# SSD and linear attention mixers, then attention block with MLP

A Trainium2 kernel in Tile, and a series of changes to it. Each change is traced through the code, then its result is given.

The kernel keeps the residual stream transposed in `kb.hT` and runs an SSD mixer, a gated linear attention mixer and a `Block` of latent attention, convolution, cross-attention and MLP. Most projections load weights by DMA on the sync queue (mostly through `load_w`), split them on ScalarE and VectorE into high and low F32R parts (`split`), and accumulate with `mm3` on TensorE in an "mm" PSUM tile, which an `emit` callback or, in `out_steps`, an add into `kb.hT` evacuates. Most projections are written as generators, so one can be advanced step by step between the matmuls of another part; `cross` does this with `fill` and `other(n)` while `by_hand` fixes the TensorE order. Semaphores follow from the recorded reads and writes of tiles, and a tile waits for a slot of its tag until an earlier tile's last accessor is done.

## The kernel

This version passes the check below. Parts that the changes do not touch are left out, as marked.

~~~python
import math
import numpy as np
from contextlib import ExitStack, contextmanager
from itertools import chain
import concourse.bass as bass
import concourse.tile as tile
from concourse import mybir
from concourse.masks import make_identity
from concourse._compat import with_exitstack
F32 = mybir.dt.float32
F32R = mybir.dt.float32r
I32 = mybir.dt.int32
U32 = mybir.dt.uint32
AF = mybir.ActivationFunctionType
ALU = mybir.AluOpType
PSUM = bass.MemoryType.PSUM
DRAM = bass.MemoryType.DRAM
P = 128
S = 512
NT = 4
D = 1024
KD = 8
EPS = 1e-6
BIG = 1.0e30
EARLY = 60
SPLIT = 20
WSP = 4
PMM = 3
class Cols:
    def __init__(self, kb, items):
# ... lines 31 to 37 left out
        self.cols = kb.const.tile([P, nt * P], F32, name="cols")
# ... lines 39 to 47 left out
    def load(self):
        nc, kb = self.kb.nc, self.kb
        assert len(self.todo) <= NT
        raw = kb.act.tile([P, NT, P], F32, tag="sq", name="colraw", bufs=2)
# ... lines 52 to 54 left out
        for t, parts in enumerate(self.todo):
            used = max(o + m for o, m, _ in parts)
            ps = kb.psc.tile([P, P], F32, tag="sa", name="colps")
# ... lines 58 to 62 left out
class PsumTags:
    def __init__(self, pool, **banks):
        self.pool, self.banks = pool, banks
    def tile(self, shape, dtype, tag, name):
        return self.pool.tile(shape, dtype, tag=tag, name=name, bufs=self.banks[tag])
class KB:
    def __init__(self, ctx, tc, I, out):
        self.tc, self.nc, self.I, self.out = tc, tc.nc, I, out
        nc = self.nc
        pool = lambda name, bufs, **k: ctx.enter_context(tc.tile_pool(name=name, bufs=bufs, **k))
# ... lines 73 to 78 left out
        self.ident = self.const.tile([P, P], F32, name="ident")
        make_identity(nc, self.ident)
        self.ones = self.const.tile([P, P], F32, name="ones")
        nc.gpsimd.memset(self.ones, 1.0)
        self.mhalf = self.const.tile([P, 8], F32, name="mhalf")
        nc.gpsimd.memset(self.mhalf, -0.5)
        self.hT = self.const.tile([P, KD, S], F32, name="hT")
        self.uh = self.const.tile([P, KD, S], F32R, name="uh")
        self.ul = self.const.tile([P, KD, S], F32R, name="ul")
    def small_banks(self, ctx, name, **banks):
        self.psc = PsumTags(ctx.enter_context(self.tc.tile_pool(name=name, bufs=1, space=PSUM)), **banks)
    def by_hand(self):
        return self.tc.manual_schedule(engines={self.nc.tensor.engine})
    @contextmanager
    def later(self, n):
# ... lines 94 to 96 left out
    def load_w(self, src, k):
        raw = self.wraw.tile([P, 2048], F32, tag="w", name="wraw")
        n = src.shape[1]
        v = raw[:, : k * n].rearrange("p (k n) -> p k n", n=n)
        with self.tc.high_priority(offset=EARLY):
            self.nc.sync.dma_start(v, src.rearrange("(k p) n -> p k n", p=P))
        return v
    def split(self, v):
        nc = self.nc
        k, n = v.shape[1], v.shape[2]
        hi = self.wsp.tile([P, 1024], F32R, tag="wh", name="whi")[:, : k * n].rearrange("p (k n) -> p k n", n=n)
        lo = self.wsp.tile([P, 1024], F32R, tag="wl", name="wlo")[:, : k * n].rearrange("p (k n) -> p k n", n=n)
        with self.tc.high_priority(offset=SPLIT):
            nc.scalar.copy(hi, v)
            nc.vector.tensor_tensor(out=lo, in0=v, in1=hi.bitcast(F32), op=ALU.subtract)
        return hi, lo
    def mm3(self, out, ah, al, bh, bl, start, stop):
        nc = self.nc
# ... lines 115 to 117 left out
    def drain(self, steps):
        for _ in steps:
            pass
    def chan(self, *a, **k):
        self.drain(self.chan_steps(*a, **k))
    def chan_steps(self, W, c0, m, emit, xh=None, xl=None, k=KD):
        xh = self.uh if xh is None else xh
        xl = self.ul if xl is None else xl
        n = xh.shape[2]
        per = 2048 // (k * P)
        for i0 in range(0, m, per):
            g = min(per, m - i0)
            raw = self.load_w(W[:, c0 + i0 * P : c0 + (i0 + g) * P], k)
            step = max(1, 1024 // (k * P))
            for j0 in range(0, g, step):
                gg = min(step, g - j0)
                hi, lo = self.split(raw[:, :, j0 * P : (j0 + gg) * P])
                for j in range(gg):
                    ps = self.pmm.tile([P, S], F32, tag="mm", name="mmps")
                    for kk in range(k):
                        self.mm3(ps[:, :n], hi[:, kk, j * P : (j + 1) * P], lo[:, kk, j * P : (j + 1) * P],
                                 xh[:, kk, :], xl[:, kk, :], kk == 0, kk == k - 1)
                        if kk == k - 1:
                            emit(i0 + j0 + j, ps[:, :n])
                        yield
    def tok(self, *a, **k):
        self.drain(self.tok_steps(*a, **k))
    def tok_steps(self, W, c0, emit, xh=None, xl=None, k=KD, width=256):
# ... lines 146 to 153 left out
        for t in range(nt):
            ps = self.pmm.tile([P, S], F32, tag="mm", name="mmps")
            for kk in range(k):
# ... lines 157 to 161 left out
                yield
    def hilo(self, hi, lo, src, scale):
        nc = self.nc
        nc.scalar.activation(hi, src, AF.Copy, scale=scale) if not isinstance(scale, float) or scale != 1.0 else nc.scalar.copy(hi, src)
        if isinstance(scale, float) and scale == 1.0:
            nc.vector.tensor_tensor(out=lo, in0=src, in1=hi.bitcast(F32), op=ALU.subtract)
        else:
            nc.vector.scalar_tensor_tensor(out=lo, in0=src, scalar=scale, in1=hi.bitcast(F32),
                                           op0=ALU.mult, op1=ALU.subtract)
    def sums(self, acc):
        nc = self.nc
        n = acc.shape[1] // P
        ps = self.psc.tile([P, NT, 2], F32, tag="sa", name="stps")
        for j in range(n):
            nc.tensor.matmul(ps[:, j, 0:1], lhsT=acc[:, j * P : (j + 1) * P], rhs=self.ones[:, 0:1], start=True, stop=True)
        return ps[:, :n, 0]
    def power(self, dst, src):
        self.nc.gpsimd.tensor_tensor(out=dst, in0=src, in1=self.mhalf[:, : src.shape[1]], op=ALU.pow)
    def rstd_from_sums(self, acc, width, name):
# ... lines 181 to 183 left out
        ms = self.act.tile([P, n], F32, tag="ms", name="ms", bufs=2)
        nc.vector.tensor_scalar(out=ms, in0=sm, scalar1=1.0 / width, scalar2=EPS, op0=ALU.mult, op1=ALU.add)
        rs = self.const.tile([P, n], F32, name=name)
        self.power(rs, ms)
        return rs
    def row_bcast(self, rs, dst):
        nc = self.nc
        n = rs.shape[1]
        ps = self.psc.tile([P, S], F32, tag="sa", name="rbps")
# ... lines 193 to 196 left out
    def squares(self, src, acc, first, scale=1.0):
# ... lines 198 to 200 left out
        else:
            sq = self.act.tile([P, S], F32, tag="sq", name="sq", bufs=2)
            nc.scalar.activation(sq, src, AF.Square, scale=scale)
            nc.vector.tensor_tensor(out=acc, in0=acc, in1=sq, op=ALU.add)
    def norm(self, gname, name):
        acc = self.act.tile([P, S], F32, tag="nacc", name="nacc", bufs=2)
        for k in range(KD):
            self.squares(self.hT[:, k, :], acc, k == 0)
            self.hilo(self.uh[:, k, :], self.ul[:, k, :], self.hT[:, k, :], self.cols(gname, k))
        rs = self.rstd_from_sums(acc, D, name)
        R = self.const.tile([P, S], F32, tag="R", name="R")
        self.row_bcast(rs, R)
        rh = self.const.tile([P, NT], F32, name=name + "h")
        self.nc.vector.tensor_scalar(out=rh, in0=rs, scalar1=0.5, scalar2=None, op0=ALU.mult)
        return rs, rh, R
    def load_x(self, x, gain, xtile):
        nc = self.nc
        xr = x.rearrange("(t p) d -> t p d", p=P)
        st = self.const.tile([P, 3, NT], F32, name="xstat")
        xt, g = [], []
        row = [self.act.tile([1, S], F32, tag="nacc", name="xgain", bufs=2) for _ in range(2)]
# ... lines 222 to 227 left out
        for q in range(2):
            ps = self.psc.tile([P, S], F32, tag="sa", name="xgps")
# ... lines 230 to 237 left out
        for t in range(NT):
            ts = slice(t * P, (t + 1) * P)
            for q in range(2):
                qs = slice(q * S, (q + 1) * S)
                b = self.act.tile([P, S], F32, tag="nacc", name="xs", bufs=2)
                nc.vector.scalar_tensor_tensor(out=b, in0=xt[t][:, qs], scalar=st[:, 2, t : t + 1], in1=g[q],
                                               op0=ALU.mult, op1=ALU.mult)
                ps = self.psc.tile([P, 4, P], F32, tag="sb", name="xps")
# ... lines 246 to 251 left out
    def load_h(self):
        nc, xt = self.nc, self.xt
        for t in range(NT):
            for q in range(2):
                ps = self.psc.tile([P, 4, P], F32, tag="sb", name="xps")
                for k in range(4):
                    nc.tensor.transpose(ps[:, k, :], xt[t][:, (4 * q + k) * P : (4 * q + k + 1) * P], self.ident)
                nc.scalar.copy(self.hT[:, 4 * q : 4 * q + 4, t * P : (t + 1) * P], ps)
    def out_proj(self, *a, **k):
        self.drain(self.out_steps(*a, **k))
    def out_steps(self, W, r0, parts, m0=0, m1=KD, ahead=1):
        nc = self.nc
        ks = [(h, l, i) for h, l in parts for i in range(h.shape[1])]
        k = len(ks)
        per = 2048 // (k * P)
        per = min(per, m1 - m0)
        step = min(per, 1024 // (k * P))
        split, raw = {}, {}
        def weights(m):
            i0, j0 = (m - m0) // per, (m - m0) // step
            if i0 not in raw:
                c = m0 + i0 * per
                raw[i0] = self.load_w(W[r0 : r0 + k * P, c * P : (c + per) * P], k)
            if j0 not in split:
                o = (j0 * step - i0 * per) * P
                split[j0] = self.split(raw[i0][:, :, o : o + step * P])
            j = (m - m0) % step
            return (w[:, :, j * P : (j + 1) * P] for w in split[j0])
        groups = [range(m0, m0 + ahead)] + [range(m, m + 1) for m in range(m0 + ahead, m1)]
        for ms in groups:
            tiles = {}
            for kk, (yh, yl, i) in enumerate(ks):
                for m in ms:
                    hi, lo = weights(m)
                    if kk == 0:
                        tiles[m] = self.pmm.tile([P, S], F32, tag="mm", name="ops")
                    self.mm3(tiles[m], hi[:, kk, :], lo[:, kk, :], yh[:, i, :], yl[:, i, :], kk == 0, kk == k - 1)
                    if kk == k - 1:
                        nc.vector.tensor_tensor(out=self.hT[:, m, :], in0=tiles[m], in1=self.hT[:, m, :], op=ALU.add)
                    yield
def rope_tables(kb, tmp):
# ... lines 293 to 323 left out
    kb.sin = kb.const.tile(shp, F32, name="rsin")
    kb.cos = kb.const.tile(shp, F32, name="rcos")
# ... lines 326 to 331 left out
class SSD:
    G = 8
    def __init__(self, kb):
        self.kb = kb
        self.nc = kb.nc
        I = kb.I
        self.W = I["ssd_w_in"][0]
        self.Wo = I["ssd_w_out"][0]
    def prepare(self, ctx):
        kb, nc, I = self.kb, self.nc, self.kb.I
        kb.small_banks(ctx, "ssdp", sa=2, sb=3)
        pool = lambda name, bufs, **k: ctx.enter_context(kb.tc.tile_pool(name=name, bufs=bufs, **k))
# ... lines 344 to 346 left out
        kb.load_x(I["x"][0], I["ssd_norm"][0],
                  lambda t: self.p2.tile([P, D], F32, tag="zs" if t < 2 else "xtok", name="xt"))
    def constants(self):
# ... lines 350 to 352 left out
        self.cw = c.tile([P, n], F32, name="cw")
# ... lines 354 to 356 left out
        kb.gg = kb.const.tile([P, KD], F32, name="gg")
        nc.vector.tensor_tensor(out=kb.gg, in0=kb.cols.cols[:, a : a + KD], in1=kb.cols.cols[:, b : b + KD], op=ALU.mult)
    def steps(self):
        kb, nc, I = self.kb, self.nc, self.kb.I
        c = self.p1
        rows = c.tile([P, 2, 64], F32, name="hb")
        nc.scalar.dma_start(rows[:, 0, :], I["ssd_dt_bias"][0].rearrange("d h -> (d h)").partition_broadcast(P))
        nc.scalar.dma_start(rows[:, 1, :], I["ssd_a_log"][0].rearrange("d h -> (d h)").partition_broadcast(P))
        self.dbc = c.tile([P, 32], F32, name="dbc")
        nc.scalar.dma_start(self.dbc, I["ssd_d"][0].partition_broadcast(P))
        tri = c.tile([P, 4, P], F32, tag="e1", name="tri", bufs=2)
# ... lines 368 to 371 left out
        raw = kb.wraw.tile([P, KD, 64], F32, tag="w", name="dtraw")
        nc.sync.dma_start(raw, self.W[:, 6144:6208].rearrange("(k p) n -> p k n", p=P))
        hi, lo = kb.split(raw)
        ps = kb.pmm.tile([64, S], F32, tag="mm", name="dtps")
        for k in range(KD):
            kb.mm3(ps, hi[:, k, :], lo[:, k, :], kb.uh[:, k, :], kb.ul[:, k, :], k == 0, k == KD - 1)
        xc = c.tile([64, S], F32, tag="cbs", name="xc")
        nc.scalar.copy(xc, ps)
        pt = kb.psc.tile([P, NT, 64], F32, tag="sb", name="dtt")
        for j in range(NT):
            nc.tensor.transpose(pt[:, j, :], xc[:, j * P : (j + 1) * P], kb.ident[:64, :64])
        wk = c.tile([P, 6, NT * 64], F32, tag="sa", name="stw")
# ... lines 384 to 401 left out
        pc = kb.psc.tile([64, NT, P], F32, tag="sb", name="cumc")
# ... lines 403 to 406 left out
        cum = c.tile([64, NT, P], F32, tag="cbs", name="cum")
        nc.scalar.copy(cum, pc)
        self.cumd = kb.dram.tile([64, S], F32, name="cumd")
# ... lines 410 to 412 left out
        for i in range(2):
            ps = kb.psc.tile([P, NT, 64], F32, tag="sb", name="cumt")
# ... lines 415 to 417 left out
        pe = kb.psc.tile([P, NT, 64], F32, tag="sb", name="etps")
        nc.tensor.matmul(pe, lhsT=kb.ones, rhs=r3(la), start=True, stop=True)
        self.nlb, self.ec, self.wt, self.et = (c.tile([P, NT, 64], F32, name=nm) for nm in ("nlb", "ec", "wt", "etb"))
# ... lines 421 to 427 left out
    def conv(self, ct, ps, acc):
        kb, nc = self.kb, self.nc
        w = lambda j: self.cw[:, j * 32 + ct : j * 32 + ct + 1]
        xp = self.p2.tile([P, S + 4], F32, tag="xp", name="xp")
# ... lines 432 to 440 left out
    def project_xbc(self, g):
        kb, nc = self.kb, self.nc
        outs = {}
        def xbc(key, ct):
            def f(i, ps):
                o = self.p2.tile([P, S], F32, tag=f"xc{key}{i}", name=f"xc{key}", bufs=1 if key == "x" else 2)
# ... lines 447 to 453 left out
    def transposes(self, st):
        kb, nc = self.kb, self.nc
        xt = st["xt"] = self.p2.tile([P, NT, 256], F32, tag="xtok", name="xtok")
        bt = st["bt"] = self.p2.tile([P, NT, P], F32, tag="btok", name="btok", bufs=1)
        for src, dst in ((st["B"], bt), (st["x"][0], xt[:, :, 0:P]), (st["x"][1], xt[:, :, P:])):
            ps = kb.psc.tile([P, NT, P], F32, tag="sa", name="xtp")
# ... lines 460 to 462 left out
    def project_z(self, st):
        kb, nc = self.kb, self.nc
        zs = st["zs"] = self.p2.tile([P, NT, 256], F32, tag="zs", name="zs")
        def z(t, ps):
            th = self.p2.tile([P, 256], F32, tag="zth", name="zth")
# ... lines 468 to 470 left out
    def decays(self, st):
# ... lines 472 to 474 left out
        for h in range(4):
            es = []
            for d in range(2):
                row = 32 * d + h0 + h
                e = self.p1.tile([P, NT, P], F32, tag=f"e{d}", name="e", bufs=5 if d == 0 else 2)
# ... lines 480 to 488 left out
    def scan_a(self, st):
# ... lines 490 to 493 left out
        cb = kb.psc.tile([P, NT, P], F32, tag="sa", name="cbps")
        for c in range(NT):
            nc.tensor.matmul(cb[:, c, :], lhsT=B[:, c * P : (c + 1) * P], rhs=C[:, c * P : (c + 1) * P], start=True, stop=True)
        cbs = self.p1.tile([P, NT, P], F32, tag="cbs", name="cbs")
        nc.scalar.copy(cbs, cb)
        sa = st["sa"] = self.p1.tile([P, NT, S], F32, tag="sa", name="sa")
        def delta(c, d0, d1):
            xw = self.p2.tile([P, 2, 4, 64], F32, tag="xw", name="xw", bufs=1)
# ... lines 502 to 505 left out
            ps = kb.psc.tile([P, 2, 256], F32, tag="sa", name="dsps")
            nc.tensor.matmul(ps[:, d0:d1, :], lhsT=bt[:, c, :], rhs=xw[:, d0:d1], start=True, stop=True)
            return ps
        def carry(dst, src, d, c, ps):
            e = self.et[:, c, 32 * d + h0 : 32 * d + h0 + 4].unsqueeze(2).to_broadcast([P, 4, 64])
            nc.vector.tensor_tensor(out=h4(dst), in0=h4(src), in1=e, op=ALU.mult)
            nc.vector.tensor_tensor(out=dst, in0=ps, in1=dst, op=ALU.add)
        L = lambda c: sa[:, c, 0:256]
# ... lines 514 to 526 left out
    def scan_b(self, st):
# ... lines 528 to 531 left out
        ss = self.p2.tile([P, NT], F32, tag="ss", name="ss")
# ... lines 533 to 535 left out
        for c in range(NT):
            xd = self.p2.tile([P, 256], F32, tag="xd", name="xdsk")
# ... lines 538 to 540 left out
            cs = kb.psc.tile([P, 2, 256], F32, tag="sa" if end else "sb", name="csps")
            nc.tensor.matmul(cs[:, d0:d1, :], lhsT=C[:, c * P : (c + 1) * P],
                             rhs=sa[:, c, :].rearrange("p (d n) -> p d n", d=2)[:, d0:d1, :], start=True, stop=True)
            ti = self.p2.tile([P, 2, 256], F32, tag="ti", name="ti")
# ... lines 545 to 551 left out
            yp = kb.psc.tile([P, 256], F32, tag="sb", name="yps")
# ... lines 553 to 560 left out
    def scan_c(self, st):
        kb, nc = self.kb, self.nc
        g, ss, yg = st["g"], st["ss"], st["zs"]
        rv = self.p2.tile([P, NT], F32, tag="rv", name="rv")
# ... lines 565 to 568 left out
        yh = self.p2.tile([P, 2, S], F32R, tag="yh", name="yh", bufs=3)
        yl = self.p2.tile([P, 2, S], F32R, tag="yl", name="yl", bufs=3)
        for i in range(2):
            ps = kb.psc.tile([P, S], F32, tag="sb", name="ytp")
# ... lines 573 to 603 left out
class GLA:
# ... lines 605 to 609 left out
    def prepare(self, ctx):
        kb, nc, I = self.kb, self.nc, self.kb.I
        kb.small_banks(ctx, "glap", sa=2, sb=3)
        pool = lambda name, bufs, **k: ctx.enter_context(kb.tc.tile_pool(name=name, bufs=bufs, **k))
# ... lines 614 to 616 left out
        self.wg = c.tile([32, 2, S], F32, name="wg")
# ... lines 618 to 620 left out
        self.w2 = c.tile([P, P], F32, name="w2")
        nc.vector.tensor_scalar(out=self.w2, in0=kb.ident, scalar1=1.0, scalar2=None, op0=ALU.add)
        self.low = c.tile([P, P], F32, name="low")
# ... lines 624 to 627 left out
        with kb.later(1000):
            rope_tables(kb, c.tile([P, 8, NT, 16], F32, tag="att", name="rope"))
        raw = kb.wraw.tile([P, KD, 32], F32, tag="w", name="glraw")
        nc.sync.dma_start(raw, self.W[:, 5120:5152].rearrange("(k p) n -> p k n", p=P))
        hi, lo = kb.split(raw)
        ps = kb.pmm.tile([32, S], F32, tag="mm", name="glps")
        for k in range(KD):
            kb.mm3(ps, hi[:, k, :], lo[:, k, :], kb.uh[:, k, :], kb.ul[:, k, :], k == 0, k == KD - 1)
        self.gl = c.tile([32, S], F32, name="gl")
        nc.vector.tensor_copy(self.gl, ps)
        nc.gpsimd.tensor_tensor(out=self.gl, in0=self.gl, in1=self.R[:32], op=ALU.mult)
    def gates(self, h):
        kb, nc = self.kb, self.nc
        v3 = lambda a: a.rearrange("p (c l) -> p c l", l=P)
        cms, ws = [], []
        e = self.p1.tile([P, 2, S], F32, tag="lge", name="lge")
        pss = []
        for d in range(2):
            b = kb.cols("gla_b_gate", 4 * d + h)
            ps = kb.psc.tile([P, S], F32, tag="sa", name="lgps")
            nc.tensor.matmul(ps, lhsT=self.wg[:, d, h * P : (h + 1) * P], rhs=self.gl, start=True, stop=True)
            nc.scalar.activation(e[:, d, :], ps, AF.Abs, bias=b)
            pss.append(ps)
        nc.scalar.activation(e, e, AF.Exp, scale=-1.0)
        nc.scalar.activation(e, e, AF.Ln, bias=1.0)
        for d in range(2):
            b = kb.cols("gla_b_gate", 4 * d + h)
            lg = self.p1.tile([P, S], F32, tag="lg", name="lg", bufs=1)
            nc.vector.tensor_scalar(out=lg, in0=pss[d], scalar1=b, scalar2=0.0, op0=ALU.add, op1=ALU.min)
            nc.vector.tensor_tensor(out=lg, in0=lg, in1=e[:, d, :], op=ALU.subtract)
            cm = self.p1.tile([P, S], F32, tag=f"cm{d}", name="cm")
            for c in range(NT):
                nc.vector.tensor_tensor_scan(out=v3(cm)[:, c, :], data0=kb.ones, data1=v3(lg)[:, c, :], initial=0.0,
                                             op0=ALU.mult, op1=ALU.add)
            sm = self.p2.tile([P, 3, NT], F32, tag=f"sm{d}", name="sm")
            tot, mid, w = sm[:, 0, :], sm[:, 1, :], sm[:, 2, :]
            nc.vector.tensor_copy(tot, v3(cm)[:, :, P - 1])
            if d == 1:
                nc.vector.tensor_tensor(out=cm, in0=lg, in1=cm, op=ALU.subtract)
                nc.vector.tensor_tensor(out=v3(cm), in0=v3(cm), in1=tot.unsqueeze(2).to_broadcast([P, NT, P]), op=ALU.add)
            nc.vector.tensor_copy(mid, v3(cm)[:, :, 63 if d == 0 else 64])
            nc.vector.tensor_tensor(out=v3(cm), in0=v3(cm), in1=mid.unsqueeze(2).to_broadcast([P, NT, P]), op=ALU.subtract)
            nc.vector.tensor_tensor(out=tot, in0=tot, in1=mid, op=ALU.subtract)
            o, n = (slice(0, 3), slice(1, 4)) if d == 0 else (slice(1, 4), slice(0, 3))
            nc.vector.tensor_tensor(out=w[:, o], in0=tot[:, o], in1=mid[:, n], op=ALU.add)
            nc.scalar.activation(w[:, o], w[:, o], AF.Exp, scale=1.0 / 16)
            cms.append(cm)
            ws.append(w)
        return cms, ws
    def project(self, h):
        kb, nc = self.kb, self.nc
        q = self.p1.tile([P, S], F32, tag="q", name="q")
        k = self.p1.tile([P, S], F32, tag="k", name="k")
# ... lines 681 to 692 left out
        for d in range(2):
            for src, sc, dst, nm in ((q, 1.0 / 16, qg, "qg"), (k, -1.0 / 16, kg, "kg")):
                t = self.p1.tile([P, S], F32, tag=f"{nm}{d}", name=nm)
# ... lines 696 to 698 left out
        v = self.p2.tile([P, NT, S], F32, tag="v", name="v")
# ... lines 700 to 704 left out
        for d in range(2):
            values(d)
            ps = kb.psc.tile([P, NT, P], F32, tag="sa", name="ktp")
# ... lines 708 to 710 left out
            t = self.p1.tile([P, NT, P], F32, tag=f"kt{d}", name="kt")
# ... lines 712 to 714 left out
    def project_z(self, st):
        kb, nc = self.kb, self.nc
        h = st["h"]
        zs = self.p1.tile([P, NT, S], F32, tag="zs", name="zs")
        for j in range(2):
            def zf(t, ps, j=j):
                th = self.p2.tile([P, 256], F32, tag="zth", name="zth")
# ... lines 722 to 726 left out
    def scan_a(self, st):
# ... lines 728 to 730 left out
        for d in range(2):
            ps = kb.psc.tile([P, NT, P], F32, tag="sa", name="atp")
# ... lines 733 to 736 left out
        att = self.p1.tile([P, NT, P], F32, tag="att", name="att")
# ... lines 738 to 740 left out
        T = [{}, {}]
        for i in range(3):
            for d in range(2):
                c, n = (i, i + 1) if d == 0 else (3 - i, 2 - i)
                ps = kb.psc.tile([P, S], F32, tag="sa", name="dsp")
                nc.tensor.matmul(ps, lhsT=kt[d][:, c, :], rhs=v[:, c, :], start=True, stop=True)
                t = self.p1.tile([P, S], F32, tag=f"T{d}{n}", name="T")
# ... lines 748 to 755 left out
    def scan_b(self, st):
        kb, nc = self.kb, self.nc
        qg, v, zs, att, T = (st[n] for n in ("qg", "v", "zs", "att", "T"))
        yg = self.p1.tile([P, NT, S], F32, tag="yg", name="yg")
        for c in range(NT):
            cs = slice(c * P, (c + 1) * P)
            ps = kb.psc.tile([P, S], F32, tag="sb", name="op")
# ... lines 763 to 766 left out
            ss = self.p2.tile([P, 2], F32, tag="ss", name="ss")
            sq = self.p1.tile([P, S], F32, tag="lge", name="sqo")
# ... lines 769 to 775 left out
    def scan_c(self, st):
        kb, nc, yg = self.kb, self.nc, st["yg"]
        outs = []
        for i2 in range(2):
            yh = self.p2.tile([P, 2, S], F32R, tag="yh", name="yh", bufs=2)
            yl = self.p2.tile([P, 2, S], F32R, tag="yl", name="yl", bufs=2)
            for i in range(2):
                ps = kb.psc.tile([P, S], F32, tag="sb", name="ytp")
# ... lines 784 to 789 left out
    def run(self):
        kb = self.kb
        with ExitStack() as ctx:
            self.prepare(ctx)
            for h in range(4):
# ... lines 795 to 798 left out
                if h > 0:
                    kb.out_proj(self.Wo, (h - 1) * 512, parts, 0, cut)
                self.scan_b(st)
                if h == 3:
                    kb.out_proj(self.Wo, (h - 1) * 512, parts, cut, KD)
                parts = self.scan_c(st)
            kb.out_proj(self.Wo, 3 * 512, parts)
NEG = -3.0e38
NG0 = 6
NG1 = 8
NG2 = 2
class Stack:
    def __init__(self, tiles):
        self.tiles = tiles
        self.shape = (P, len(tiles), S)
    def __getitem__(self, at):
        p, k, c = at
        return self.tiles[k][p, c]
class Block:
    def __init__(self, kb):
# ... lines 819 to 821 left out
    def prepare(self, ctx):
        kb, nc, I = self.kb, self.nc, self.kb.I
        kb.small_banks(ctx, "blkp", sa=2, sb=2, so=1)
        pool = lambda name, bufs, **k: ctx.enter_context(kb.tc.tile_pool(name=name, bufs=bufs, **k))
        self.pool = pool
        self.p1 = pool("blkP", 1)
        self.cb = self.p1.tile([P, P], F32, name="cbias")
# ... lines 829 to 831 left out
    def enter(self):
        kb, nc = self.kb, self.nc
        acc = [kb.act.tile([P, S], F32, tag="nacc", name="nacc", bufs=2) for _ in range(2)]
# ... lines 835 to 839 left out
        st = kb.const.tile([P, 4, NT], F32, name="enst")
# ... lines 841 to 848 left out
        self.R = kb.const.tile([P, S], F32, tag="R", name="R")
        kb.row_bcast(r2, self.R)
        R1 = kb.act.tile([P, S], F32, tag="nacc", name="R1", bufs=2)
# ... lines 852 to 856 left out
    def memory(self):
        kb, nc, I = self.kb, self.nc, self.kb.I
        ss = self.pb.tile([P, 4], F32, name="mss")
        self.mh = self.pb.tile([P, KD, 256], F32R, tag="ch", name="mh")
        self.ml = self.pb.tile([P, KD, 256], F32R, tag="cl", name="ml")
        self.xk = self.pb.tile([P, 4, 256], F32, name="xk")
        self.xv = self.pb.tile([P, 2, S], F32, name="xv")
        mt = kb.wraw.tile([P, 2, D], F32, tag="w", name="memt")
        nc.sync.dma_start(mt, I["mem_2"][0].rearrange("(t p) d -> p t d", p=P))
        for t in range(2):
            nc.scalar.activation(self.xv, mt[:, t, :].rearrange("p (k n) -> p k n", n=S), AF.Square, accum_out=ss[:, t : t + 1])
        nc.vector.tensor_scalar(out=ss[:, 0:2], in0=ss[:, 0:2], scalar1=1.0 / D, scalar2=EPS, op0=ALU.mult, op1=ALU.add)
        kb.power(ss[:, 2:4], ss[:, 0:2])
        for t in range(2):
            nc.vector.tensor_scalar(out=mt[:, t, :], in0=mt[:, t, :], scalar1=ss[:, 2 + t : 3 + t], scalar2=None, op0=ALU.mult)
        for k in range(KD):
            ps = kb.psc.tile([P, 256], F32, tag="sa", name="mtp")
            for t in range(2):
                nc.tensor.transpose(ps[:, t * P : (t + 1) * P], mt[:, t, k * P : (k + 1) * P], kb.ident)
            kb.hilo(self.mh[:, k, :], self.ml[:, k, :], ps, kb.cols("norm_mem", k))
    def memory_keys(self):
        kb, nc = self.kb, self.nc
        kb.chan(kb.I["w_xkv_2"][0], 0, 4, lambda i, ps: nc.scalar.copy(self.xk[:, i, :], ps), xh=self.mh, xl=self.ml)
    def memory_values(self, j):
        kb, nc = self.kb, self.nc
        return kb.tok_steps(kb.I["w_xkv_2"][0], 512 + 256 * j,
                            lambda t, ps: nc.scalar.copy(self.xv[:, t, 256 * j : 256 * (j + 1)], ps), xh=self.mh, xl=self.ml)
    def conv_in(self, j):
        kb, nc, W = self.kb, self.nc, self.W
        z = (self.p1 if j < 3 else self.pb).tile([P, 30 + S], F32, tag="zp", name="zp", bufs=2)
        def fa(i, ps):
            nc.gpsimd.memset(z[:, 0:30], 0.0)
            nc.vector.tensor_tensor(out=z[:, 30:], in0=ps, in1=self.R, op=ALU.mult)
        def fg(i, ps):
            if j < 1:
                g = self.pa.tile([P, S], F32, tag="PT", name="cg", bufs=2)
            elif j < 3:
                g = kb.act.tile([P, S], F32, tag="nacc", name="cg", bufs=2)
            else:
                g = self.pb.tile([P, S], F32, tag="cg", name="cg")
            nc.vector.tensor_tensor(out=g, in0=ps, in1=self.R, op=ALU.mult)
            nc.scalar.activation(g, g, AF.Tanh, scale=0.5)
            nc.vector.scalar_tensor_tensor(out=z[:, 30:], in0=g, scalar=1.0, in1=z[:, 30:], op0=ALU.add, op1=ALU.mult)
            self.conv_tile(j, z)
        yield from kb.chan_steps(W, 128 * j, 1, fa)
        yield from kb.chan_steps(W, 512 + 128 * j, 1, fg)
    def project(self):
        kb, nc, I, W = self.kb, self.nc, self.kb.I, self.W
        self.cq = self.pa.tile([P, 3, S], F32, tag="kt", name="cq")
        self.ckv = self.pa.tile([P, 2, S], F32, tag="vt", name="ckv")
# ... lines 907 to 910 left out
        raw = kb.wraw.tile([P, KD, 32], F32, tag="w", name="krraw")
        nc.sync.dma_start(raw, W[:, 1664:1696].rearrange("(k p) n -> p k n", p=P))
        hi, lo = kb.split(raw)
        ps = kb.pmm.tile([32, S], F32, tag="mm", name="krps")
        for k in range(KD):
            kb.mm3(ps, hi[:, k, :], lo[:, k, :], kb.uh[:, k, :], kb.ul[:, k, :], k == 0, k == KD - 1)
        self.kr = self.pa.tile([32, S], F32, tag="PT", name="kr", bufs=2)
        nc.vector.tensor_tensor(out=self.kr, in0=ps, in1=self.R[:32], op=ALU.mult)
    def gates(self, i0, n):
        kb, nc = self.kb, self.nc
        def f(i, ps):
            if i0 + i < NG1:
                g = self.p1.tile([P, S], F32, tag="gt", name="gt", bufs=NG1)
            else:
                g = self.pb.tile([P, S], F32, tag="gt", name="gt", bufs=16 - NG1)
            nc.vector.tensor_tensor(out=g, in0=ps, in1=self.R, op=ALU.mult)
            nc.scalar.activation(g, g, AF.Tanh, scale=0.5)
            self.gt[(i0 + i + 8) % 16] = g
        return kb.chan_steps(self.W, 1696 + P * ((i0 + 8) % 16), n, f)
    def conv_tile(self, j, z):
        kb, nc = self.kb, self.nc
        if j == 0:
            a = kb.cols.at["conv_w_2"]
            self.cw = self.p1.tile([P, 124], F32, name="cw2")
            nc.vector.tensor_scalar(out=self.cw, in0=kb.cols.cols[:, a : a + 124], scalar1=0.5, scalar2=None, op0=ALU.mult)
            self.ca = {}
        acc = self.ca[j] = (self.p1 if j < 3 else self.pb).tile([P, S], F32, name=f"cacc{j}")
        w = lambda i: self.cw[:, 4 * i + j : 4 * i + j + 1]
        nc.scalar.activation(acc, z[:, 30:], AF.Identity, scale=w(30), bias=kb.cols("conv_b_2", j))
        for i in range(30):
            with kb.later(1500):
                nc.vector.scalar_tensor_tensor(out=acc, in0=z[:, i : i + S], scalar=w(i), in1=acc, op0=ALU.mult, op1=ALU.add)
    def conv_norm(self):
        kb, nc = self.kb, self.nc
        sm = self.pb.tile([P, S], F32, tag="cg", name="csum")
        nc.gpsimd.tensor_tensor(out=sm, in0=self.ca[0], in1=self.ca[1], op=ALU.add)
        for j in (2, 3):
            nc.gpsimd.tensor_tensor(out=sm, in0=sm, in1=self.ca[j], op=ALU.add)
        ps = kb.psc.tile([P, S], F32, tag="sa", name="cmps")
        nc.tensor.matmul(ps, lhsT=kb.ones, rhs=sm, start=True, stop=True)
        acc = kb.act.tile([P, S], F32, tag="nacc", name="nacc", bufs=2)
        for j in range(4):
            c = self.ca[j]
            nc.vector.scalar_tensor_tensor(out=c, in0=ps, scalar=-1.0 / 512, in1=c, op0=ALU.mult, op1=ALU.add)
            kb.squares(c, acc, j == 0)
        rs = kb.rstd_from_sums(acc, 512, "rs_ln")
        R = self.pb.tile([P, S], F32, tag="cg", name="Rln")
        kb.row_bcast(rs, R)
        gb = self.p1.tile([P, 8], F32, name="lngb")
        a, b = kb.cols.at["ln_g"], kb.cols.at["ln_b"]
        nc.vector.tensor_scalar(out=gb[:, 0:4], in0=kb.cols.cols[:, a : a + 4], scalar1=0.5, scalar2=None, op0=ALU.mult)
        nc.vector.tensor_scalar(out=gb[:, 4:8], in0=kb.cols.cols[:, b : b + 4], scalar1=0.5, scalar2=None, op0=ALU.mult)
        self.ch = self.pb.tile([P, 4, S], F32R, tag="ch", name="ch")
        self.cl = self.pb.tile([P, 4, S], F32R, tag="cl", name="cl")
        for j in range(4):
            c = self.ca[j]
            nc.vector.tensor_tensor(out=c, in0=c, in1=R, op=ALU.mult)
            th = self.pb.tile([P, S], F32, tag="zp", name="lnth", bufs=2)
            nc.scalar.activation(th, c, AF.Tanh, scale=gb[:, j : j + 1], bias=gb[:, 4 + j : 5 + j])
            nc.scalar.activation(c, c, AF.Identity, scale=gb[:, j : j + 1], bias=gb[:, 4 + j : 5 + j])
            nc.vector.scalar_tensor_tensor(out=c, in0=th, scalar=1.0, in1=c, op0=ALU.add, op1=ALU.mult)
            kb.hilo(self.ch[:, j, :], self.cl[:, j, :], c, 1.0)
    def latents(self):
        kb, nc, I = self.kb, self.nc, self.kb.I
        def prep(src, n, gname, name, h, l):
            acc = kb.act.tile([P, S], F32, tag="nacc", name="nacc", bufs=2)
# ... lines 977 to 980 left out
        self.qt = self.pa.tile([P, NT, 8, 96], F32, tag="qt", name="qt")
        h, l = (self.p1.tile([P, 3, S], F32R, tag=t, name="latq") for t in ("oh", "ol"))
        h, l, rq = prep(self.cq, 3, "q_norm", "rs_q", h, l)
        rqs = self.p1.tile([P, NT], F32, name="rqs")
# ... lines 985 to 990 left out
        h, l = (Stack([self.p1.tile([P, S], F32R, tag="gt", name="latkv", bufs=NG1) for _ in range(2)]) for _ in range(2))
        h, l, rk = prep(self.ckv, 2, "kv_norm", "rs_kv", h, l)
        self.kt = self.pa.tile([P, NT, 8, 64], F32, tag="kt", name="kt")
        self.vt = self.pa.tile([P, NT, 8, 64], F32, tag="vt", name="vt")
# ... lines 995 to 1000 left out
        ps = kb.psc.tile([P, NT, 32], F32, tag="sa", name="krtp")
        for t in range(NT):
            nc.tensor.transpose(ps[:, t, :], self.kr[:, t * P : (t + 1) * P], kb.ident[:32, :32])
        krt = self.pa.tile([P, NT, 32], F32, name="krt")
        nc.vector.tensor_copy(krt, ps)
        kro = self.pa.tile([P, NT, 32], F32, name="kro")
        tm = self.pa.tile([P, NT, 16], F32, name="krtm")
# ... lines 1008 to 1015 left out
        self.kT = [self.pa.tile([96, S], F32, name=f"kT{i}") for i in range(2)]
        ps = kb.psc.tile([96, S], F32, tag="sa", name="krp")
# ... lines 1018 to 1025 left out
        w = [self.pa.tile(shp, F32, tag=t, name="rw", bufs=b) for t, b in (("qT", 2), ("qT", 2), ("P3", 2))]
# ... lines 1027 to 1033 left out
    def softmax(self, ps, n, dst):
        nc = self.nc
        mx = self.p1.tile([P, 3], F32, tag="smx", name="smx", bufs=4)
# ... lines 1037 to 1040 left out
    def attend(self, fill):
        kb, nc = self.kb, self.nc
        self.oh = self.p1.tile([P, 4, S], F32R, tag="oh", name="oh")
        self.ol = self.p1.tile([P, 4, S], F32R, tag="ol", name="ol")
        qT, prob, op = {}, {}, {}
        def other(n):
            for _ in range(n):
                next(fill, None)
        def turn(h):
            if h > 7:
                return
            qT[h] = self.pa.tile([96, S], F32, tag="qT", name="qT", bufs=2)
            for src, dst in ((self.qt, qT[h]), (self.kt, self.kT[h % 2][0:64, :])):
                n = dst.shape[0]
                ps = kb.psc.tile([96, S], F32, tag="sb", name="qtp")
                for t in range(NT):
                    nc.tensor.transpose(ps[:n, t * P : (t + 1) * P], src[:, t, h, :], kb.ident)
                nc.scalar.copy(dst, ps[:n])
        def score(h, i):
            if h > 7:
                return
            n = (i + 1) * P
            ps = kb.psc.tile([P, S], F32, tag="sa", name="scp")
            nc.tensor.matmul(ps[:, :n], lhsT=qT[h][:, i * P : (i + 1) * P], rhs=self.kT[h % 2][:, :n], start=True, stop=True)
            nc.vector.tensor_tensor(out=ps[:, i * P : n], in0=ps[:, i * P : n], in1=self.cb, op=ALU.add)
            prob[h, i] = self.pa.tile([P, n], F32, tag=f"P{i}", name="P", bufs=2)
            self.softmax(ps[:, :n], n, prob[h, i])
        def value(h, js):
            out = []
            for j in js:
                ps = kb.psc.tile([P, S], F32, tag="sb", name="ptp")
                for i in range(j, NT):
                    nc.tensor.transpose(ps[:, i * P : (i + 1) * P], prob[h, i][:, j * P : (j + 1) * P], kb.ident)
                pt = self.pa.tile([P, S], F32, tag="PT", name="PT", bufs=2)
# ... lines 1075 to 1077 left out
        def weigh(h, pts):
            hp, hh = h // 2, h % 2
            if hp not in op:
                op[hp] = kb.psc.tile([P, S], F32, tag="so", name="ops")
            for j, pt in pts:
                nc.tensor.matmul(op[hp][64 * hh : 64 * hh + 64, j * P :], lhsT=self.vt[:, j, h, :], rhs=pt[:, j * P :],
                                 start=j == 0, stop=j == NT - 1)
            if hh == 1 and pts[-1][0] == NT - 1:
                kb.hilo(self.oh[:, hp, :], self.ol[:, hp, :], op[hp], 1.0)
# ... lines 1087 to 1108 left out
    def merge(self):
        kb, nc, I = self.kb, self.nc, self.kb.I
        mh, ml = kb.uh, kb.ul
        def fm(i, ps):
            g = self.gt[8 + i]
            nc.vector.scalar_tensor_tensor(out=g, in0=g, scalar=1.0, in1=ps, op0=ALU.add, op1=ALU.mult)
        def fc(i, ps):
            g = self.gt[i]
            nc.vector.scalar_tensor_tensor(out=g, in0=g, scalar=1.0, in1=ps, op0=ALU.add, op1=ALU.mult)
            nc.gpsimd.tensor_tensor(out=g, in0=g, in1=self.gt[8 + i], op=ALU.add)
            kb.hilo(mh[:, i, :], ml[:, i, :], g, 0.5)
        kb.chan(I["w_mla_out_2"][0], 0, KD, fm, xh=self.oh, xl=self.ol, k=4)
        kb.drain(self.gates(16 - NG2, NG2))
        kb.chan(I["w_conv_out_2"][0], 0, KD, fc, xh=self.ch, xl=self.cl, k=4)
        kb.out_proj(I["w_out_2"][0], 0, [(mh, ml)])
    def cross(self):
        kb, nc, I = self.kb, self.nc, self.kb.I
        _, _, R = kb.norm("norm_xattn", "rs_x")
        xq = self.pb.tile([P, 4, S], F32, tag="ch", name="xq")
        oh = self.p1.tile([P, 4, S], F32R, tag="oh", name="xoh")
        ol = self.p1.tile([P, 4, S], F32R, tag="ol", name="xol")
        fill = chain(kb.chan_steps(I["w_xq_2"][0], 0, 4, lambda i, ps: nc.vector.scalar_tensor_tensor(
            out=xq[:, i, :], in0=ps, scalar=128.0 ** -0.5, in1=R, op0=ALU.mult, op1=ALU.mult)),
            kb.out_steps(I["w_xo_2"][0], 0, [(oh, ol)], ahead=3))
        prob, pt = {}, {}
        def other(n):
            for _ in range(n):
                next(fill, None)
        def score(h, i):
            if h > 3:
                return
            ps = kb.psc.tile([P, 2, 256], F32, tag="sa", name="xsp")
            for j in range(2):
                c = (2 * i + j) * P
                nc.tensor.matmul(ps[:, j, :], lhsT=xq[:, h, c : c + P], rhs=self.xk[:, h, :], start=True, stop=True)
            pb = prob[h, i] = self.pb.tile([P, 2, 256], F32, tag="gt", name="xP", bufs=16 - NG1)
            mx = self.pb.tile([P, 3, 2], F32, name="xmx", bufs=4)
            nc.vector.tensor_reduce(out=mx[:, 0, :], in_=ps, axis=mybir.AxisListType.X, op=ALU.max, negate=True)
            for j in range(2):
                nc.scalar.activation(pb[:, j, :], ps[:, j, :], AF.Exp, bias=mx[:, 0, j : j + 1], accum_out=mx[:, 1, j : j + 1])
            nc.vector.reciprocal(mx[:, 2, :], mx[:, 1, :])
            for j in range(2):
                nc.vector.tensor_scalar(out=pb[:, j, :], in0=pb[:, j, :], scalar1=mx[:, 2, j : j + 1], scalar2=None, op0=ALU.mult)
        def turn(h, i):
            if i == 0:
                pt[h] = [kb.psc.tile([P, S], F32, tag="sb", name="xptp") for _ in range(2)]
            for j in range(2):
                c = (2 * i + j) * P
                for m in range(2):
                    nc.tensor.transpose(pt[h][m][:, c : c + P], prob[h, i][:, j, m * P : (m + 1) * P], kb.ident)
            if i == 1:
                for m in range(2):
                    t = self.pb.tile([P, S], F32, tag="gt", name="xPT", bufs=16 - NG1)
                    nc.scalar.copy(t, pt[h][m])
                    pt[h][m] = t
        def weigh(h):
            op = kb.psc.tile([P, S], F32, tag="so", name="xop")
            for m in range(2):
                nc.tensor.matmul(op, lhsT=self.xv[:, m, h * P : (h + 1) * P], rhs=pt[h][m], start=m == 0, stop=m == 1)
            kb.hilo(oh[:, h, :], ol[:, h, :], op, 1.0)
        with kb.by_hand():
            other(13)
            score(0, 0)
            score(0, 1)
            other(5)
            turn(0, 0)
            score(1, 0)
            other(2)
            turn(0, 1)
            score(1, 1)
            other(4)
            turn(1, 0)
            weigh(0)
            other(2)
            score(2, 0)
            turn(1, 1)
            other(2)
            score(2, 1)
            other(2)
            weigh(1)
            other(2)
            turn(2, 0)
            turn(2, 1)
            score(3, 0)
            score(3, 1)
            other(3)
            weigh(2)
            other(3)
            turn(3, 0)
            turn(3, 1)
            other(2)
            weigh(3)
            other(1)
        kb.drain(fill)
    def mlp(self):
        kb, nc, I = self.kb, self.nc, self.kb.I
        rs, _, _ = kb.norm("norm_mlp", "rs_m")
        r2 = self.pc.tile([P, NT], F32, name="r2")
        nc.vector.tensor_tensor(out=r2, in0=rs, in1=rs, op=ALU.mult)
        ht = self.pc.tile([P, NT, D], F32, name="ht")
        fg = self.pc.tile([P, D], F32, name="fg")
        nc.scalar.dma_start(fg, I["final_norm_g_2"].partition_broadcast(P))
        for t in range(NT):
            for q in range(2):
                ps = kb.psc.tile([P, S], F32, tag="sb", name="htp")
                for j in range(4):
                    nc.tensor.transpose(ps[:, j * P : (j + 1) * P], kb.hT[:, 4 * q + j, t * P : (t + 1) * P], kb.ident)
                nc.scalar.copy(ht[:, t, q * S : (q + 1) * S], ps)
        W1, W2 = I["w_mlp1_2"][0], I["w_mlp2_2"][0]
        def up(q):
            fh = self.pc.tile([P, KD, S], F32R, tag="fh", name="ffh", bufs=2)
            fl = self.pc.tile([P, KD, S], F32R, tag="fl", name="ffl", bufs=2)
            def f(i, ps):
                r = self.pc.tile([P, S], F32, tag="rl", name="rl", bufs=2)
                nc.scalar.activation(r, ps, AF.Relu)
                nc.vector.tensor_tensor(out=r, in0=r, in1=r, op=ALU.mult)
                kb.hilo(fh[:, i, :], fl[:, i, :], r, 1.0)
            kb.chan(W1, 1024 * q, KD, f)
            return fh, fl
        def down(q, ff):
            for n in range(4):
                def f(t, ps, n=n):
                    o = ht[:, t, 256 * n : 256 * (n + 1)]
                    nc.vector.scalar_tensor_tensor(out=o, in0=ps, scalar=r2[:, t : t + 1], in1=o, op0=ALU.mult, op1=ALU.add)
                    if q == 3 and n == 3:
                        self.finish(t, ht, fg)
                kb.tok(W2[1024 * q : 1024 * (q + 1), :], 256 * n, f, xh=ff[0], xl=ff[1])
        prev = None
        for q in range(4):
            cur = up(q)
            if prev is not None:
                down(q - 1, prev)
            prev = cur
        down(3, prev)
    def finish(self, t, ht, fg):
        kb, nc = self.kb, self.nc
        ss = self.pc.tile([P, 2], F32, tag="fss", name="fss", bufs=2)
        sq = self.pc.tile([P, D], F32, tag="rl", name="fsq", bufs=2)
# ... lines 1247 to 1251 left out
    def run(self):
        kb = self.kb
        with ExitStack() as ctx:
            self.prepare(ctx)
            self.gt = {}
            with ExitStack() as cx:
                self.pa = cx.enter_context(kb.tc.tile_pool(name="blkA", bufs=1))
                self.enter()
                self.project()
                kb.drain(self.conv_in(0))
                self.latents()
                kb.drain(self.gates(0, 2))
                fill = chain(self.conv_in(1), self.gates(2, NG0 - 2), self.conv_in(2), self.gates(NG0, NG1 - NG0))
                self.attend(fill)
                kb.drain(fill)
            self.pb = ctx.enter_context(kb.tc.tile_pool(name="blkB", bufs=1))
            kb.drain(self.conv_in(3))
            self.memory()
            kb.drain(self.gates(NG1, 16 - NG1 - NG2))
            self.memory_keys()
            for j in range(2):
                kb.drain(self.memory_values(j))
# ... lines 1274 to 1276 left out
        with ExitStack() as ctx:
            kb.small_banks(ctx, "mlpp", sa=2, sb=3)
            self.pc = ctx.enter_context(kb.tc.tile_pool(name="blkC", bufs=1))
            self.mlp()
def rows(ap):
    return ap.rearrange("(t p) -> t p", p=P)
@with_exitstack
def kernel_body(ctx: ExitStack, tc: tile.TileContext, I: dict, out: bass.AP):
# ... lines 1285 to 1308 left out
_INS = ["x", "ssd_norm", "ssd_w_in", "ssd_conv_w", "ssd_conv_b", "ssd_dt_bias", "ssd_a_log", "ssd_d", "ssd_gnorm",
# ... lines 1310 to 1313 left out
def kernel(**inputs):
# ... lines 1315 to 1318 left out
    for name in _INS:
        a = np.ascontiguousarray(inputs[name])
        arrays[f"in_{name}_dram"] = a
        aps[name] = nc.dram_tensor(f"in_{name}_dram", a.shape, mybir.dt.from_np(a.dtype), kind="ExternalInput").ap()
    out = nc.dram_tensor("out_0_dram", (S, D), F32, kind="ExternalOutput").ap()
# ... lines 1324 to 1328 left out
~~~

## The check

Each version is built for the chip and then run in the instruction-level simulator with its race detector on. The run must end, and the outputs must be finite and agree with the reference within bounds. A version can fail by a data race (a PSUM bank conflict among them), a semaphore race, a deadlock, NaN or inf, wrong values, a read of memory that it has not written, or a refusal by the build. The simulator fills memory that was never written with NaN and refuses most reads of bytes that still belong to an earlier tile. Tile gives a tile its slot at its first write; tiles of one tag take their slots in the order in which the code first writes them, while other ready work may be reordered; a deadlock over slots is found when the kernel is built.

## Change 1, to the kernel above

~~~diff
--- before.py
+++ after.py
@@ -23,7 +23,6 @@
 EPS = 1e-6
 BIG = 1.0e30
 EARLY = 60
-SPLIT = 20
 WSP = 4
 PMM = 3
 class Cols:
@@ -89,6 +88,8 @@
         self.psc = PsumTags(ctx.enter_context(self.tc.tile_pool(name=name, bufs=1, space=PSUM)), **banks)
     def by_hand(self):
         return self.tc.manual_schedule(engines={self.nc.tensor.engine})
+    def early(self):
+        return self.tc.high_priority(offset=EARLY)
     @contextmanager
     def later(self, n):
         self.tc.cur_priority += n
@@ -98,7 +99,7 @@
         raw = self.wraw.tile([P, 2048], F32, tag="w", name="wraw")
         n = src.shape[1]
         v = raw[:, : k * n].rearrange("p (k n) -> p k n", n=n)
-        with self.tc.high_priority(offset=EARLY):
+        with self.early():
             self.nc.sync.dma_start(v, src.rearrange("(k p) n -> p k n", p=P))
         return v
     def split(self, v):
@@ -106,7 +107,7 @@
         k, n = v.shape[1], v.shape[2]
         hi = self.wsp.tile([P, 1024], F32R, tag="wh", name="whi")[:, : k * n].rearrange("p (k n) -> p k n", n=n)
         lo = self.wsp.tile([P, 1024], F32R, tag="wl", name="wlo")[:, : k * n].rearrange("p (k n) -> p k n", n=n)
-        with self.tc.high_priority(offset=SPLIT):
+        with self.early():
             nc.scalar.copy(hi, v)
             nc.vector.tensor_tensor(out=lo, in0=v, in1=hi.bitcast(F32), op=ALU.subtract)
         return hi, lo
@@ -806,7 +807,6 @@
 NEG = -3.0e38
 NG0 = 6
 NG1 = 8
-NG2 = 2
 class Stack:
     def __init__(self, tiles):
         self.tiles = tiles
@@ -925,8 +925,8 @@
                 g = self.pb.tile([P, S], F32, tag="gt", name="gt", bufs=16 - NG1)
             nc.vector.tensor_tensor(out=g, in0=ps, in1=self.R, op=ALU.mult)
             nc.scalar.activation(g, g, AF.Tanh, scale=0.5)
-            self.gt[(i0 + i + 8) % 16] = g
-        return kb.chan_steps(self.W, 1696 + P * ((i0 + 8) % 16), n, f)
+            self.gt[i0 + i] = g
+        return kb.chan_steps(self.W, 1696 + P * i0, n, f)
     def conv_tile(self, j, z):
         kb, nc = self.kb, self.nc
         if j == 0:
@@ -1118,7 +1118,6 @@
             nc.gpsimd.tensor_tensor(out=g, in0=g, in1=self.gt[8 + i], op=ALU.add)
             kb.hilo(mh[:, i, :], ml[:, i, :], g, 0.5)
         kb.chan(I["w_mla_out_2"][0], 0, KD, fm, xh=self.oh, xl=self.ol, k=4)
-        kb.drain(self.gates(16 - NG2, NG2))
         kb.chan(I["w_conv_out_2"][0], 0, KD, fc, xh=self.ch, xl=self.cl, k=4)
         kb.out_proj(I["w_out_2"][0], 0, [(mh, ml)])
     def cross(self):
@@ -1167,10 +1166,10 @@
                 nc.tensor.matmul(op, lhsT=self.xv[:, m, h * P : (h + 1) * P], rhs=pt[h][m], start=m == 0, stop=m == 1)
             kb.hilo(oh[:, h, :], ol[:, h, :], op, 1.0)
         with kb.by_hand():
-            other(13)
+            other(10)
             score(0, 0)
             score(0, 1)
-            other(5)
+            other(8)
             turn(0, 0)
             score(1, 0)
             other(2)
@@ -1267,7 +1266,7 @@
             self.pb = ctx.enter_context(kb.tc.tile_pool(name="blkB", bufs=1))
             kb.drain(self.conv_in(3))
             self.memory()
-            kb.drain(self.gates(NG1, 16 - NG1 - NG2))
+            kb.drain(self.gates(NG1, 16 - NG1))
             self.memory_keys()
             for j in range(2):
                 kb.drain(self.memory_values(j))
~~~

The change gives the weight splits the `EARLY` priority, stores gates under unrotated `gt` indices, drains all remaining gates before `merge`, and moves three `other` steps past the first scores. Two things are to be checked: whether each `gt` entry holds the gate columns that `fm` and `fc` expect, and whether `fill` has written `xq[:, h, :]` before each `score(h, i)` reads it.

`chan_steps` calls `emit(i0 + j0 + j, ps[:, :n])`, so the callback's `i` counts 128-column blocks past `c0`. With `c0` equal to `1696 + P * i0`, the tile is block `i0 + i`, and `self.gt[i0 + i] = g` files it under that number. The calls are `gates(0, 2)`, `gates(2, 4)`, `gates(6, 2)` and `gates(8, 8)`: blocks 0 to 15 once each, eight in `p1` and eight in `pb`, all written before `merge`. `fm` reads `gt[8 + i]` and `fc` reads `gt[i]`, so columns and readers agree.

For `w_xq_2`, `k` is 8 and `emit` precedes each tile's eighth yield, so heads 0 to 3 of `xq` are written at steps 8, 16, 24 and 32. Head 0 is scored after step 10, head 1 after 18 and 20, head 2 after 26 and 28, head 3 after 32. `out_steps` first reads `oh` heads at steps 33, 36, 39 and 42; `weigh` writes them after 24, 30, 35 and 40. `early()` changes only priority; the subtract still reads `hi` after the copy.

Verdict: it passes the check.

Result: the version passed the check.

## Change 2, on top of change 1

~~~diff
--- before.py
+++ after.py
@@ -1166,10 +1166,10 @@
                 nc.tensor.matmul(op, lhsT=self.xv[:, m, h * P : (h + 1) * P], rhs=pt[h][m], start=m == 0, stop=m == 1)
             kb.hilo(oh[:, h, :], ol[:, h, :], op, 1.0)
         with kb.by_hand():
-            other(10)
+            other(13)
             score(0, 0)
             score(0, 1)
-            other(8)
+            other(5)
             turn(0, 0)
             score(1, 0)
             other(2)
~~~

The change makes `cross` issue thirteen `fill` steps before the scores of head 0 and five after them, in place of ten and eight. Two things are to be checked: whether `xq[:, h, :]` is written before each `score(h, i)` reads it, and whether the "mm" accumulation left open at step thirteen keeps its bank and partial sum until its remaining steps are issued.

With `k` = 8, `emit` precedes the eighth yield of each `w_xq_2` tile, so heads 0 to 3 of `xq` are written at steps 8, 16, 24 and 32. Head 0 is now scored after step 13. `other(5)` brings the count to 18, and the later calls give 20, 24, 26, 28, 30 and 32. Head 1 is scored after 18 and 20, head 2 after 26 and 28, head 3 after 32. Every score matmul stands behind the write that it reads.

Steps 9 to 13 issue `kk` 0 to 4 of tile 1 into an "mm" tile of [P, S] F32, which is 2 KiB and fills a bank. The four score matmuls that follow write "sa" tiles from the separate pool of `small_banks`. The Trainium skill (PSUM — Partial Sum Buffer) confines the clearing of written-bits by a starting matmul to the bank of its own output, so tile 1 keeps its bits. Its slot stays held until the `emit` read at step 16. Steps 14 to 16 therefore add `kk` 5 to 7 to an intact sum.

Verdict: it passes the check.

Result: the version passed the check.

## Change 3, on top of change 1

~~~diff
--- before.py
+++ after.py
@@ -1127,7 +1127,7 @@
         oh = self.p1.tile([P, 4, S], F32R, tag="oh", name="xoh")
         ol = self.p1.tile([P, 4, S], F32R, tag="ol", name="xol")
         fill = chain(kb.chan_steps(I["w_xq_2"][0], 0, 4, lambda i, ps: nc.vector.scalar_tensor_tensor(
-            out=xq[:, i, :], in0=ps, scalar=128.0 ** -0.5, in1=R, op0=ALU.mult, op1=ALU.mult)),
+            out=xq[:, i, :], in0=ps, scalar=128.0 ** -0.5, in1=R, op0=ALU.mult, op1=ALU.mult)), self.memory_values(1),
             kb.out_steps(I["w_xo_2"][0], 0, [(oh, ol)], ahead=3))
         prob, pt = {}, {}
         def other(n):
@@ -1169,35 +1169,25 @@
             other(10)
             score(0, 0)
             score(0, 1)
-            other(8)
-            turn(0, 0)
-            score(1, 0)
-            other(2)
-            turn(0, 1)
-            score(1, 1)
-            other(4)
-            turn(1, 0)
-            weigh(0)
-            other(2)
-            score(2, 0)
-            turn(1, 1)
-            other(2)
-            score(2, 1)
-            other(2)
-            weigh(1)
-            other(2)
-            turn(2, 0)
-            turn(2, 1)
-            score(3, 0)
-            score(3, 1)
+            other(6)
+            for h in range(3):
+                other(2)
+                turn(h, 0)
+                score(h + 1, 0)
+                other(2)
+                turn(h, 1)
+                score(h + 1, 1)
+                other(2)
+                if h > 0:
+                    weigh(h - 1)
+                other(10 if h == 2 else 2)
+            turn(3, 0)
             other(3)
+            turn(3, 1)
             weigh(2)
             other(3)
-            turn(3, 0)
-            turn(3, 1)
-            other(2)
             weigh(3)
-            other(1)
+            other(6)
         kb.drain(fill)
     def mlp(self):
         kb, nc, I = self.kb, self.nc, self.kb.I
@@ -1268,8 +1258,7 @@
             self.memory()
             kb.drain(self.gates(NG1, 16 - NG1))
             self.memory_keys()
-            for j in range(2):
-                kb.drain(self.memory_values(j))
+            kb.drain(self.memory_values(0))
             self.conv_norm()
             self.merge()
             self.cross()
~~~

The change moves `memory_values(1)` from before `conv_norm` into the `fill` chain of `cross` and rewrites the hand-ordered schedule around it. Two things are to be checked: whether `self.mh` and `self.ml` still own their "ch" and "cl" slots when `memory_values(1)` reads them, and whether the second half of `xv` is written before `weigh(2)` and `weigh(3)` read it.

`mh` and `self.ch` share tag "ch" of `blkB`, opened with `bufs=1`, so the first `hilo` write of `self.ch` needs `mh` released. The last readers of `mh` are now the `memory_values(1)` matmuls, which `by_hand` keeps behind the 32 `w_xq_2` steps. Those steps read `kb.uh`, which `norm("norm_xattn", "rs_x")` fills from the `hT` that `merge` updates. `merge` projects what `fc` wrote, and `fc` evacuates matmuls with `xh=self.ch`. So `self.ch` waits for `mh`, `mh` for `memory_values(1)`, that for `merge`, and `merge` for `self.ch`.

The weights jam with it. `w_conv_out_2` takes two loads of two splits, which fill the `WSP = 4` slots of "wh" and stay until matmuls read `self.ch`. The next split, for `w_out_2`, gets no slot, and its loads back up.

For `xv`, the 256 tokens of `mh` give two tiles of eight steps, 33 to 48, while `weigh(2)` stands after 51 and `weigh(3)` after 54. That order is right but is never reached.

Verdict: it deadlocks.

Result: the version deadlocked.

~~~text
DeadlockException: Deadlock detected!
Tile ch_11152 (needed by I-11159, InstTensorCopy from kernel.py::166) is waiting for a slot of tag 'ch' (without tag= or offset=, a tile's tag is its name) of pool 'blkB' (bufs=1); all of that tag's slots are held by mh_10610.
Tile whi_11472 (needed by I-11474, InstTensorCopy from kernel.py::111) is waiting for a slot of tag 'wh' of pool 'wsp' (bufs=4); all of that tag's slots are held by whi_11316, whi_11354, whi_11394, whi_11432.
Tile wraw_11594 (needed by I-11595, InstDMACopy from kernel.py::103) is waiting for a slot of tag 'w' of pool 'wraw' (bufs=2); all of that tag's slots are held by wraw_11470, wraw_11532.
If the tiles on a line above must be live at the same time, raise bufs= for their tag or give some of them another tag.
[cut]
~~~

## Change 4, on top of change 1

~~~diff
--- before.py
+++ after.py
@@ -1127,7 +1127,7 @@
         oh = self.p1.tile([P, 4, S], F32R, tag="oh", name="xoh")
         ol = self.p1.tile([P, 4, S], F32R, tag="ol", name="xol")
         fill = chain(kb.chan_steps(I["w_xq_2"][0], 0, 4, lambda i, ps: nc.vector.scalar_tensor_tensor(
-            out=xq[:, i, :], in0=ps, scalar=128.0 ** -0.5, in1=R, op0=ALU.mult, op1=ALU.mult)),
+            out=xq[:, i, :], in0=ps, scalar=128.0 ** -0.5, in1=R, op0=ALU.mult, op1=ALU.mult)), self.memory_values(1),
             kb.out_steps(I["w_xo_2"][0], 0, [(oh, ol)], ahead=3))
         prob, pt = {}, {}
         def other(n):
~~~

The change adds `memory_values(1)` to the `fill` chain in `cross`, while the earlier call before `conv_norm` and the `other` counts stay. Two things are to be checked: whether `xv` holds correct values for `weigh(2)` and `weigh(3)` around its second write, and whether `self.mh` and `self.ml` still own the "ch" and "cl" slots when the added steps read them.

Both halves of `xv` are still drained before `conv_norm`, so `xv` is complete when `cross` begins. The added steps start at 33, behind 32 steps for `w_xq_2`, and their copies fall at steps 40 and 48. `weigh(2)` stands after step 35 and `weigh(3)` after step 40. The second write recomputes the same product of `mh` and the same `w_xkv_2` columns, so either order leaves the right values.

`mh` and `self.ch` share tag "ch" of `blkB`, and "cl" pairs `ml` with `self.cl`, each with one slot. A slot comes free after its tile's last accessor, and for `mh` that is now a matmul in `fill`. The first `hilo` of `conv_norm` therefore waits for `cross`. `cross` waits for `merge`: its `norm` reads the `hT` that `merge` updates from `fc`, whose matmuls take `xh=self.ch`. The circle is closed. Meanwhile the four splits of `w_conv_out_2` hold all `WSP = 4` "wh" slots until `self.ch` exists, so the split for `w_out_2` stops, and the added splits stand behind it in tag order.

Verdict: it deadlocks.

Result: the version deadlocked.

~~~text
DeadlockException: Deadlock detected!
Tile ch_11214 (needed by I-11221, InstTensorCopy from kernel.py::166) is waiting for a slot of tag 'ch' (without tag= or offset=, a tile's tag is its name) of pool 'blkB' (bufs=1); all of that tag's slots are held by mh_10610.
Tile whi_11534 (needed by I-11536, InstTensorCopy from kernel.py::111) is waiting for a slot of tag 'wh' of pool 'wsp' (bufs=4); all of that tag's slots are held by whi_11378, whi_11416, whi_11456, whi_11494.
Tile wraw_11656 (needed by I-11657, InstDMACopy from kernel.py::103) is waiting for a slot of tag 'w' of pool 'wraw' (bufs=2); all of that tag's slots are held by wraw_11532, wraw_11594.
If the tiles on a line above must be live at the same time, raise bufs= for their tag or give some of them another tag.
[cut]
~~~

## Change 5, on top of change 1

~~~diff
--- before.py
+++ after.py
@@ -1169,35 +1169,25 @@
             other(10)
             score(0, 0)
             score(0, 1)
-            other(8)
-            turn(0, 0)
-            score(1, 0)
-            other(2)
-            turn(0, 1)
-            score(1, 1)
-            other(4)
-            turn(1, 0)
-            weigh(0)
-            other(2)
-            score(2, 0)
-            turn(1, 1)
-            other(2)
-            score(2, 1)
-            other(2)
-            weigh(1)
-            other(2)
-            turn(2, 0)
-            turn(2, 1)
-            score(3, 0)
-            score(3, 1)
+            other(6)
+            for h in range(3):
+                other(2)
+                turn(h, 0)
+                score(h + 1, 0)
+                other(2)
+                turn(h, 1)
+                score(h + 1, 1)
+                other(2)
+                if h > 0:
+                    weigh(h - 1)
+                other(10 if h == 2 else 2)
+            turn(3, 0)
             other(3)
+            turn(3, 1)
             weigh(2)
             other(3)
-            turn(3, 0)
-            turn(3, 1)
-            other(2)
             weigh(3)
-            other(1)
+            other(6)
         kb.drain(fill)
     def mlp(self):
         kb, nc, I = self.kb, self.nc, self.kb.I
@@ -1268,8 +1258,7 @@
             self.memory()
             kb.drain(self.gates(NG1, 16 - NG1))
             self.memory_keys()
-            for j in range(2):
-                kb.drain(self.memory_values(j))
+            kb.drain(self.memory_values(0))
             self.conv_norm()
             self.merge()
             self.cross()
~~~

The change rewrites the hand-ordered schedule in `cross` as a loop with new `other` counts, and drains only `memory_values(0)` before `conv_norm`. Two things are to be checked: whether each `out_steps` matmul that reads `oh[:, h, :]` and `ol[:, h, :]` is issued after `weigh(h)` writes them, and whether every `xv` column that `weigh` reads holds projected memory values.

`fill` holds 32 `w_xq_2` steps, then `out_steps` with `ahead=3`: steps 33 to 35 read `oh[:, 0, :]`, 36 to 38 read `oh[:, 1, :]`, 39 to 41 head 2 and 42 to 44 head 3. The counts are 10 and 16, then 24 after the pass `h` = 0. In the pass `h` = 1, `weigh(0)` stands after step 30 and the count ends at 32. In the pass `h` = 2 the first two `other(2)` calls issue steps 33 to 36, and the third reaches 38; only then comes `weigh(1)`.

Step 36 thus reads head 1 of `xoh` before `weigh(1)` issues. TensorE runs matmuls in program order (the Trainium skill, TensorE: Matmul & The Clock Gate), so the write cannot come first. `xoh` took its "oh" slot at `weigh(0)`, but head 1's bytes still belong to `self.oh` of `attend`. The simulator refuses the read; a chip would multiply stale values.

Columns 256 to 511 of `xv` are a second fault: only `memory_values(0)` runs, leaving the `AF.Square` scratch there. It would show only in the final values, and `weigh(2)` comes after step 51.

Verdict: it reads memory that it has not written, or goes out of bounds.

Result: the version read memory that it had not written, or went out of bounds.

~~~text
RuntimeError: Attempt to read data for sbuf tensor xoh_11776 (id: 1261) accessed memory that's potentially conflicting with
  - oh_9487 (line 1043, id: 990)
~~~

## Change 6, on top of change 1

~~~diff
--- before.py
+++ after.py
@@ -1268,8 +1268,7 @@
             self.memory()
             kb.drain(self.gates(NG1, 16 - NG1))
             self.memory_keys()
-            for j in range(2):
-                kb.drain(self.memory_values(j))
+            kb.drain(self.memory_values(0))
             self.conv_norm()
             self.merge()
             self.cross()
~~~

The change replaces the loop that drained `memory_values(0)` and `memory_values(1)` with a single drain of `memory_values(0)`. Two things are to be checked: whether columns 256 to 511 of `xv` hold projected values when `weigh(2)` and `weigh(3)` read them, and whether `conv_norm` can take the "ch" and "cl" slots once the remaining readers of `self.mh` and `self.ml` are done.

`xv` is [P, 2, S], and its first writer is `memory`: `nc.scalar.activation(self.xv, ...)` with `AF.Square` uses the whole tile as scratch for the sums in `ss`, once for each `t`. After the second pass all 512 columns of both rows hold squares of the raw memory. `memory_values(j)` then writes columns `256 * j : 256 * (j + 1)`, so the single drain of `memory_values(0)` replaces columns 0 to 255 only. `weigh(h)` takes `self.xv[:, m, h * P : (h + 1) * P]`. Heads 0 and 1 read projected values; head 2 reads columns 256 to 383 and head 3 columns 384 to 511, which are squares. These bytes belong to `xv` and are finite, so the read is neither refused nor NaN.

The readers of `mh` and `ml` are `memory_keys` and `memory_values(0)`, both drained ahead of `conv_norm` in program order. Their matmuls need nothing from `conv_norm`, so the slots come free and `self.ch` and `self.cl` take them.

Heads 2 and 3 enter `oh`, pass through `w_xo_2` and are added to `hT`, so the output values are wrong.

Verdict: it gives wrong values.

Result: the version gave wrong values.

~~~text
output 0 (1, 512, 1024): relative error 6.532e-01 (under 2e-2 is asked for); farthest at (0, 366, 135): 15.178300857543945 for -10.934457778930664
~~~

## Change 7, on top of change 1

~~~diff
--- before.py
+++ after.py
@@ -925,8 +925,8 @@
                 g = self.pb.tile([P, S], F32, tag="gt", name="gt", bufs=16 - NG1)
             nc.vector.tensor_tensor(out=g, in0=ps, in1=self.R, op=ALU.mult)
             nc.scalar.activation(g, g, AF.Tanh, scale=0.5)
-            self.gt[i0 + i] = g
-        return kb.chan_steps(self.W, 1696 + P * i0, n, f)
+            self.gt[(i0 + i + 8) % 16] = g
+        return kb.chan_steps(self.W, 1696 + P * ((i0 + 8) % 16), n, f)
     def conv_tile(self, j, z):
         kb, nc = self.kb, self.nc
         if j == 0:
~~~

The change rotates the gate order by eight, so that `gates` loads weight columns from `(i0 + 8) % 16` and stores under `(i0 + i + 8) % 16`. Two things are to be checked: whether column block and `gt` index agree for every tile of each `gates` call, and whether each "gt" tile in `p1` or `pb` stays live until `fm` or `fc` reads it.

`chan_steps` hands `f` an `i` that counts consecutive 128-column blocks from `c0`, so a tile holds block `(i0 + 8) % 16 + i`, while its key is `(i0 + i + 8) % 16`. The two differ only if a call crosses 16. `gates(0, 2)` gives 8 and 9, `gates(2, 4)` gives 10 to 13, `gates(6, 2)` gives 14 and 15, and `gates(8, 8)` gives 0 to 7. No call wraps, and each of the sixteen blocks is filed once under its own number.

The pool is still chosen by `i0 + i < NG1`, so `p1` holds blocks 8 to 15 and `pb` blocks 0 to 7. Each "gt" tag has eight slots for eight gates; the `latkv` tiles that also use the tag in `p1` come earlier, in `latents`. `fm` updates `gt[8 + i]` in place, and `fc` reads `gt[i]` and `gt[8 + i]`. Those accesses hold the slots until done. The next "gt" tiles of `pb` are `xP` in `cross`, behind `merge`, and their first writes wait for a released slot.

Verdict: it passes the check.

Result: the version passed the check.
